# A change to a kernel

A Trainium2 kernel in Tile for eight cores. Each change is traced through the code before it is run; then its result is given, and at the end why.

## The inputs

From the reference program:

~~~python
D_MODEL = 1024
BATCH = 1
SEQ = 2048
DEPTH = 1
N_MIXERS = 2
EPS = 1e-6
ATT_Q_HEADS = 16
ATT_KV_HEADS = 4
ATT_GROUP = ATT_Q_HEADS // ATT_KV_HEADS
ATT_HEAD_DIM = 64
WINDOW = 128
ATT_BLOCK = 128
REL_BUCKETS = 32
REL_MAX_DIST = 128
RET_HEADS = 4
RET_QK_DIM = D_MODEL // RET_HEADS
RET_V_DIM = 2 * RET_QK_DIM
RET_CHUNK = 128
ROPE_BASE = 10000.0
FFN_HIDDEN = -(-8 * D_MODEL // (3 * 256)) * 256
kernel_name = 'hybrid_swa_sink_retention_encoder'
_drawn_inputs = setup_float32
def setup_float32(seed: int = 0) -> dict:
    key = jax.random.key(0)
    ks = jax.random.split(key, 20)
    D = D_MODEL
    n_att = (DEPTH + N_MIXERS - 1) // N_MIXERS
    n_ret = DEPTH // N_MIXERS
    f32 = jnp.float32
    def w(k, shape, fan_in, scale=1.0):
        return jax.random.normal(k, shape, f32) * (scale * fan_in ** -0.5)
    att_qkv_w = (ATT_Q_HEADS + 2 * ATT_KV_HEADS) * ATT_HEAD_DIM
    ret_in_w = 2 * RET_HEADS * RET_QK_DIM + 2 * RET_HEADS * RET_V_DIM
    gam = 1.0 - np.exp(np.linspace(math.log(1 / 32), math.log(1 / 512), RET_HEADS))
    base_logit = jnp.asarray(np.log(gam / (1.0 - gam)), f32)
    return {
        'x': jax.random.normal(ks[0], (BATCH, SEQ, D), f32),
        'c': jax.random.normal(ks[1], (BATCH, D), f32),
        'rel_bias': jax.random.normal(ks[2], (REL_BUCKETS, ATT_Q_HEADS), f32) * 0.5,
        'att_w_qkv': w(ks[3], (n_att, D, att_qkv_w), D),
        'att_w_o': w(ks[4], (n_att, ATT_Q_HEADS * ATT_HEAD_DIM, D), ATT_Q_HEADS * ATT_HEAD_DIM),
        'att_sink': jax.random.normal(ks[5], (n_att, ATT_Q_HEADS), f32),
        'ret_w_in': w(ks[6], (n_ret, D, ret_in_w), D),
        'ret_w_o': w(ks[7], (n_ret, RET_HEADS * RET_V_DIM, D), RET_HEADS * RET_V_DIM),
        'ret_decay_fwd': base_logit[None] + 0.1 * jax.random.normal(ks[8], (n_ret, RET_HEADS), f32),
        'ret_decay_bwd': base_logit[None] + 0.1 * jax.random.normal(ks[9], (n_ret, RET_HEADS), f32),
        'ada_w': w(ks[10], (DEPTH, D, 6 * D), D, 0.5),
        'ada_b': 0.02 * jax.random.normal(ks[11], (DEPTH, 6 * D), f32),
        'mix_norm_pre': 1.0 + 0.05 * jax.random.normal(ks[12], (DEPTH, D), f32),
        'mix_norm_post': 1.0 + 0.05 * jax.random.normal(ks[13], (DEPTH, D), f32),
        'ffn_norm_pre': 1.0 + 0.05 * jax.random.normal(ks[14], (DEPTH, D), f32),
        'ffn_norm_post': 1.0 + 0.05 * jax.random.normal(ks[15], (DEPTH, D), f32),
        'ffn_w_in': w(ks[16], (DEPTH, D, 2 * FFN_HIDDEN), D),
        'ffn_w_out': w(ks[17], (DEPTH, FFN_HIDDEN, D), FFN_HIDDEN),
    }
def setup_float32(seed=0):
    import zlib
    import numpy as np
    out = dict(_drawn_inputs(seed))
    spreads = {}
    factors = {'att_sink': 8.0,
     'mix_norm_pre': 4.959,
     'mix_norm_post': 3.444,
     'ffn_norm_pre': 3.089,
     'ffn_norm_post': 4.093}
    for name, (base, spread) in spreads.items():
        noise = np.random.default_rng([zlib.crc32(name.encode()), seed]).standard_normal(out[name].shape)
        drawn = base * np.exp(spread * noise) if base else spread * noise
        out[name] = __import__('jax').numpy.asarray(drawn.astype(out[name].dtype))
    for name, factor in factors.items():
        out[name] = (out[name] * factor).astype(out[name].dtype)
    return out
def setup_inputs():
    return {k: jnp.asarray(v).astype(jnp.bfloat16) for k, v in setup_float32(0).items()}
~~~

## The kernel

This version passes the check below.

~~~python
import math
from contextlib import ExitStack
import ml_dtypes
import numpy as np
import concourse.bass as bass
from concourse import mybir
from concourse.libnrt import (
    PhysicalAddress,
    get_dma_mask_from_physical,
    logical_to_physical_core_id,
)
from concourse.libnrt import TRN2_NUM_CORES_PER_NODE as NODE
F32 = mybir.dt.float32
BF16 = mybir.dt.bfloat16
F16 = mybir.dt.float16
ALU = mybir.AluOpType
ACTF = mybir.ActivationFunctionType
GROUPS = [list(range(8))]
NEG = -1e30
def input_shard_spec():
    return {}
def _chip(arm):
    me = arm.logical % 8
    return me, [logical_to_physical_core_id(arm.logical - me + r, arm.node_id_4, trn_type="TRN2") for r in range(8)]
def _engines(mask):
    return bin(mask).count("1")
def _bucket_table():
    t = np.zeros((33, 512), np.float32)
    for r in range(512):
        rel = r - 255
        n = abs(rel)
        nb, max_exact = 16, 8
        nf = np.float32(max(n, 1))
        large = max_exact + int(
            np.float32(np.log(nf / np.float32(max_exact))) / np.float32(math.log(128 / max_exact)) * np.float32(nb - max_exact)
        )
        large = min(large, nb - 1)
        t[(nb if rel > 0 else 0) + (n if n < max_exact else large), r] = 1.0
        if n > 128:
            t[32, r] = NEG
    return t
def kernel(tc, ins, outs):
    nc = tc.nc
    x = ins["x"][0]
    out = outs[0][0]
    wqkv = ins["att_w_qkv"][0]
    wo = ins["att_w_o"][0]
    adaw = ins["ada_w"][0]
    win = ins["ffn_w_in"][0]
    wout = ins["ffn_w_out"][0]
    onehot_d = nc.inline_tensor(_bucket_table().astype(ml_dtypes.bfloat16), name="bucket_onehot")
    edge = np.zeros((8, 2), np.float32)
    edge[0, 0] = 8 * NEG
    edge[7, 1] = 8 * NEG
    edge_d = nc.inline_tensor(edge, name="edge_mask")
    ident_d = nc.inline_tensor(np.eye(128, dtype=np.float32), name="ident128")
    pick = np.zeros((8, 4, 128), np.float32)
    for i, r in enumerate((0, 1, 6, 7)):
        pick[r, i, :] = 1.0
    sel_d = nc.inline_tensor(pick, name="gate_rows")
    ones_d = nc.inline_tensor(np.ones((4, 512), ml_dtypes.bfloat16), name="ones")
    pid = nc.partition_id()
    with ExitStack() as es:
        const = es.enter_context(tc.sbuf_pool(name="const", bufs=1))
        wpool = es.enter_context(tc.sbuf_pool(name="wts", bufs=13))
        act = es.enter_context(tc.sbuf_pool(name="act", bufs=1))
        work = es.enter_context(tc.sbuf_pool(name="work", bufs=2))
        dram = es.enter_context(tc.tile_pool(name="dram", bufs=1, space=bass.MemoryType.DRAM))
        psS = es.enter_context(tc.psum_pool(name="psS", bufs=3))
        psT = es.enter_context(tc.psum_pool(name="psT", bufs=2))
        psG = es.enter_context(tc.psum_pool(name="psG", bufs=3))
        E = mybir.EngineType
        order = es.enter_context(ExitStack())
        order.enter_context(tc.manual_schedule(engines={E.PE, E.DVE, E.Activation, E.Pool, E.SP}))
        def b2k(name, dt=BF16):
            return work.tile([128, 1024], dt, name=name, tag="b2k", bufs=5)
        def wtile(name):
            return wpool.tile([128, 4096], BF16, name=name, tag="w")
        aw1 = wtile("aw1")[:, 0:2048].rearrange("p (j n) -> p j n", j=8)
        nc.sync.dma_start(
            out=aw1, in_=adaw[:, bass.ds(pid * 256, 256)].rearrange("(p j) n -> p j n", j=8)
        )
        c_sb = const.tile([128, 8], BF16, name="c_sb")
        nc.scalar.dma_start(out=c_sb[:], in_=ins["c"][0].rearrange("(p j) -> p j", j=8))
        qT = act.tile([128, 4, 2, 2, 256], F16, name="qT")
        rb = const.tile([33, 16], BF16, name="rb")
        nc.vector.memset(rb[32:33, :], 1.0)
        zero = work.tile([128, 384], BF16, name="pts", bufs=3)
        nc.vector.memset(zero[:], 0.0)
        nc.scalar.dma_start(out=rb[0:32, :], in_=ins["rel_bias"][:, :])
        oh = const.tile([33, 512], BF16, name="oh")
        nc.scalar.dma_start(out=oh[:], in_=onehot_d[:, :])
        ident_f = const.tile([128, 128], F32, name="ident_f")
        nc.scalar.dma_start(out=ident_f[:], in_=ident_d[:, :])
        nc.vector.memset(qT[64:128, :, 0, :, :], 0.0)
        nc.vector.memset(qT[0:64, :, 1, :, :], 0.0)
        xs = act.tile([128, 2, 1024], BF16, name="xs")
        nc.sync.dma_start(
            out=xs[:], in_=x[bass.ds(pid * 256, 256), :].rearrange("(t p) d -> p t d", p=128)
        )
        wkv = wtile("wkv")
        wkv_v = wkv[:].rearrange("p (k n) -> p k n", k=8)
        nc.sync.dma_start(
            out=wkv_v[:, :, 0:256], in_=wqkv[:, 1024:1280].rearrange("(k p) n -> p k n", p=128)
        )
        nrow = const.tile([16, 128], BF16, name="nrow")
        nc.scalar.dma_start(out=nrow[0:8, :], in_=ins["mix_norm_pre"][0].rearrange("(k p) -> k p", p=128))
        nc.scalar.dma_start(out=nrow[8:16, :], in_=ins["ffn_norm_pre"][0].rearrange("(k p) -> k p", p=128))
        ab1 = const.tile([1, 256], BF16, name="ab1")
        nc.sync.dma_start(out=ab1[:], in_=ins["ada_b"][0:1, bass.ds(pid * 256, 256)])
        nrd = dram.tile([8, 512], BF16, name="nrd")
        nc.gpsimd.dma_start(out=nrd[0:2, :], in_=ins["mix_norm_post"][0].rearrange("(r n) -> r n", r=2))
        nc.gpsimd.dma_start(out=nrd[2:6, :], in_=ones_d[:, :])
        nc.gpsimd.dma_start(out=nrd[6:8, :], in_=ins["ffn_norm_post"][0].rearrange("(r n) -> r n", r=2))
        one = const.tile([1, 1], F16, name="one")
        nc.vector.memset(one[:], 1.0)
        def keep_warm(n):
            w = psS.tile([128, 384], F32, name="warm", tag="s")
            for _ in range(n):
                nc.tensor.matmul(w[:, 0:256], zero[:, 0:128], zero[:, 0:256], start=True, stop=True)
        mhalf = const.tile([128, 1], F32, name="mhalf")
        nc.vector.memset(mhalf[:], -0.5)
        rx_v = []
        def rstd_of(ssq, name):
            r = work.tile([128, 1], F32, name=name, tag="rstd", bufs=8)
            v = work.tile([128, 1], F32, name=name + "v", tag="rstd", bufs=8)
            nc.vector.tensor_scalar(v[:], ssq, 1024 * 1e-6, None, ALU.add)
            rx_v.append(nc.gpsimd.tensor_tensor(r[:], v[:], mhalf[:], ALU.pow))
            return r
        bvs = const.tile([128, 2, 4, 8], BF16, name="bvs")
        bvd = dram.tile([2, 512, 8], BF16, name="bvd")
        keep_warm(7)
        bvp = psG.tile([128, 4, 16], F32, name="bvp", tag="g")
        for j in range(4):
            nc.tensor.matmul(bvp[:, j, :], oh[:, j * 128 : (j + 1) * 128], rb[:], start=True, stop=True)
        nc.vector.tensor_scalar(bvs[:].rearrange("p t j h -> p j t h"), bvp[:].rearrange("p j (t h) -> p j t h", t=2), 8.0, None, ALU.mult)
        keep_warm(13)
        nc.scalar.dma_start(out=bvd[:].rearrange("t (j p) h -> p t j h", p=128), in_=bvs[:])
        m1s = work.tile([1, 256], F32, name="m1s", tag="f2k", bufs=2)
        m1 = const.tile([8, 256], F32, name="m1")
        with tc.collective(replica_groups=GROUPS, shared_outs=[m1[:]], sems=1) as cc:
            edge_sb = const.tile([128, 2], F32, name="edge_sb")
            nc.gpsimd.dma_start(
                out=edge_sb[:], in_=edge_d[bass.ds(pid, 1), :].rearrange("o n -> (o n)").partition_broadcast(128)
            )
            sink_b = const.tile([128, 16], BF16, name="sink_b")
            nc.gpsimd.dma_start(out=sink_b[:], in_=ins["att_sink"][0].partition_broadcast(128))
            th = const.tile([128, 8], F32, name="th")
            nc.scalar.activation(th[:], c_sb[:], ACTF.Tanh, scale=0.5)
            cu = const.tile([128, 8], F32, name="cu")
            nc.vector.scalar_tensor_tensor(cu[:], th[:], 1.0, c_sb[:], ALU.add, ALU.mult)
            cact = const.tile([128, 8], F16, name="cact")
            nc.vector.tensor_scalar(cact[:], cu[:], 0.5, None, ALU.mult)
            ident16 = const.tile([128, 128], F16, name="ident16")
            m1p = psG.tile([128, 512], F32, name="m1p", tag="g")
            for j in range(8):
                nc.tensor.matmul(m1p[0:1, 0:256], cact[:, j : j + 1], aw1[:, j, :], start=j == 0, stop=False)
            nc.tensor.matmul(m1p[0:1, 0:256], one[:], ab1[:], start=False, stop=True)
            keep_warm(9)
            nc.vector.tensor_copy(ident16[:], ident_f[:])
            ssq = [work.tile([128, 1], F32, name="ssq", bufs=8) for _ in range(2)]
            nc.scalar.activation(b2k("junk")[:], xs[:, 0, :], ACTF.Square, accum_out=ssq[0][:])
            nc.vector.tensor_tensor_reduce(
                b2k("junk")[:], xs[:, 1, :], xs[:, 1, :], 1.0, 0.0, ALU.mult, ALU.add, ssq[1][:]
            )
            m1s_copy = nc.vector.tensor_copy(m1s[:], m1p[0:1, 0:256])
            rx = [rstd_of(ssq[t][:], "rx") for t in range(2)]
            (recv,) = cc.sems
            inc = cc.remote_dma_broadcast_einops(m1[:], m1s[:], remote_sem=recv, repeat="R p f -> S (R p) f")
            cc.wait_inc(recv, inc, acquire=[m1[:]])
        sync_dep = mybir.DependencyInfo(mybir.DependencyClass.Sync, mybir.DependencyReason.DATA)
        bulk = []
        after = []
        def load(out_, in_, mb):
            d = nc.sync.dma_start(out=out_, in_=in_)
            if after:
                tc.add_manual_dep(d.ins, after.pop().ins.name, sync_dep)
            depth = 0.0
            for prev, size in reversed(bulk):
                depth += size
                if depth >= 1.0:
                    tc.add_manual_dep(d.ins, prev.ins.name, sync_dep)
                    break
            bulk.append((d, mb))
        wq = [wtile(f"wq{i}")[:].rearrange("p (k c) -> p k c", k=8) for i in range(2)]
        def load_columns(dst, n, c0):
            load(dst[:, :, n * 256 : (n + 1) * 256], wqkv[:, c0 : c0 + 256].rearrange("(k p) n -> p k n", p=128), 0.5)
        bias = act.tile([128, 5, 2, 128, 8], BF16, name="bias")
        def load_bias(i, j0, t):
            toep = bass.AP(bvd[:].tensor, bvd[:].offset + (t * 512 + j0) * 8, [[8, 128], [1, 1024]])
            load(bias[:, i, t], toep.rearrange("p (k h) -> p k h", h=8), 0.25)
        aw2 = wtile("aw2")[:].rearrange("p (j n) -> p j n", j=8)
        def load_aw2(i):
            load(
                aw2[:, :, i * 256 : (i + 1) * 256],
                adaw[:, bass.ds(pid * 512 + 2048 + i * 256, 256)].rearrange("(p j) n -> p j n", j=8),
                0.5,
            )
        load_columns(wq[0], 0, 0)
        after.append(rx_v[1])
        load_bias(3, 0, 0)
        load_columns(wkv_v, 1, 1280)
        load_bias(1, 256, 0)
        load_bias(2, 128, 0)
        hT = act.tile([128, 8, 256], F16, name="hT", tag="hg0")
        xns = []
        for t in range(2):
            xns.append(b2k("xn", F16))
            nc.vector.tensor_scalar(xns[t][:], xs[:, t, :], rx[t][:], 32.0, ALU.mult, ALU.mult)
        ident = const.tile([128, 128], BF16, name="ident")
        nc.vector.tensor_copy(ident[:], ident_f[:])
        for t in range(2):
            tp = psT.tile([128, 8, 128], F16, name="tp", tag="t")
            for k in range(8):
                nc.tensor.transpose(tp[:, k, :], xns[t][:, k * 128 : (k + 1) * 128], ident16[:])
            dst = hT[:, :, (1 - t) * 128 : (2 - t) * 128]
            if t == 0:
                nc.vector.tensor_copy(dst, tp[:])
            else:
                nc.scalar.copy(dst, tp[:])
        nps = psG.tile([128, 16], BF16, name="nps", tag="g")
        nc.tensor.transpose(nps[:], nrow[:], ident[0:16, 0:16])
        ncol = const.tile([128, 16], F32, name="ncol")
        nc.vector.tensor_copy(ncol[:], nps[:])
        m2s = work.tile([1, 512], F32, name="m2s", tag="f2k", bufs=2)
        def ada2_half(i):
            m2p = psG.tile([128, 512], F32, name="m2p", tag="g")
            for j in range(8):
                nc.tensor.matmul(
                    m2p[0:1, 0:256], cact[:, j : j + 1], aw2[:, j, i * 256 : (i + 1) * 256], start=j == 0, stop=False
                )
                if j == 3:
                    yield
            sl = slice(i * 256, (i + 1) * 256)
            nc.tensor.matmul(m2p[0:1, 0:256], one[:], ab2[:, sl], start=False, stop=True)
            nc.vector.tensor_tensor(m2s[:, sl], m2p[0:1, 0:256], nr[:, sl], ALU.mult)
            yield
        t1 = psG.tile([128, 2, 8], F32, name="t1", tag="g")
        for h in range(2):
            nc.tensor.transpose(t1[:, h, :], m1[:, h * 128 : (h + 1) * 128], ident_f[0:8, 0:8])
        keep_warm(6)
        sh1 = const.tile([128, 8], F32, name="sh1")
        a1 = const.tile([128, 8], F32, name="a1")
        nc.vector.tensor_copy(sh1[:].rearrange("p (r h) -> p r h", h=2), t1[:, :, 0:4].rearrange("p h r -> p r h"))
        nc.vector.scalar_tensor_tensor(
            a1[:].rearrange("p (r h) -> p r h", h=2),
            t1[:, :, 4:8].rearrange("p h r -> p r h"),
            1.0,
            ncol[:, 0:8].rearrange("p (r h) -> p r h", h=2),
            ALU.add,
            ALU.mult,
        )
        for k in range(8):
            if k in (2, 5):
                nc.scalar.activation(
                    hT[:, k, :], hT[:, k, :], ACTF.Identity, bias=sh1[:, k : k + 1], scale=a1[:, k : k + 1]
                )
            else:
                nc.vector.tensor_scalar(
                    hT[:, k, :], hT[:, k, :], a1[:, k : k + 1], sh1[:, k : k + 1], ALU.mult, ALU.add
                )
        flip = const.tile([128, 128], BF16, name="flip")
        nc.vector.tensor_copy(flip[:], ident_f[:, ::-1])
        nsink = const.tile([128, 16], F32, name="nsink")
        nc.vector.tensor_scalar(nsink[:], sink_b[:], -1.0, None, ALU.mult)
        kT = act.tile([128, 4, 4, 128], F16, name="kT")
        vv = act.tile([128, 4, 256], F16, name="vv")
        for pr in range(2):
            ps = psG.tile([128, 256], F32, name="psk", tag="g")
            for k in range(8):
                nc.tensor.matmul(
                    ps[:], wkv_v[:, k, pr * 128 : (pr + 1) * 128], hT[:, k, :], start=k == 0, stop=k == 7
                )
            for n in range(2):
                src = ps[n * 64 : n * 64 + 64, :].rearrange("p (t n) -> p t n", t=2)
                for half in (slice(0, 64), slice(64, 128)):
                    if pr == 0:
                        k_copy = nc.vector.tensor_copy(kT[half, 1:3, pr * 2 + n, :], src)
                    else:
                        k_copy = nc.scalar.copy(kT[half, 1:3, pr * 2 + n, :], src)
        after.append(k_copy)
        def q_proj(n):
            ps = psG.tile([128, 2, 256], F32, name="psq", tag="g")
            w = wq[n // 2]
            for u in range(2):
                c0 = (n % 2) * 256 + u * 128
                for k in range(8):
                    nc.tensor.matmul(ps[:, u, :], w[:, k, c0 : c0 + 128], hT[:, k, :], start=k == 0, stop=k == 7)
                    if k % 4 == 3 and (u, k) != (1, 7):
                        yield
            nc.vector.tensor_copy(qT[0:64, n, 0, :, :], ps[0:64, :, ::-1])
            nc.scalar.copy(qT[64:128, n, 1, :, :], ps[64:128, :, ::-1])
            yield
        for _ in q_proj(0):
            pass
        nc.vector.tensor_scalar(bias[:, 0, 0], bias[:, 3, 0], edge_sb[:, 0:1], None, ALU.add)
        for u in range(2):
            ps = psG.tile([128, 256], F32, name="psv", tag="g")
            for k in range(8):
                nc.tensor.matmul(
                    ps[:],
                    hT[:, k, u * 128 : (u + 1) * 128],
                    wkv_v[:, k, 256:512],
                    start=k == 0,
                    stop=k == 7,
                )
            nc.scalar.copy(vv[:, 1 + u, :], ps[:])
        load_columns(wq[0], 1, 256)
        load_columns(wq[1], 0, 512)
        for i, j0 in ((3, 0), (1, 256), (2, 128)):
            load_bias(i, j0, 1)
        load_columns(wq[1], 1, 768)
        for i in range(2):
            load_aw2(i)
        sel = const.tile([8, 4, 128], F32, name="sel")
        nc.sync.dma_start(out=sel[:], in_=sel_d[:, :, :])
        ab2 = const.tile([1, 512], BF16, name="ab2")
        nc.sync.dma_start(out=ab2[:], in_=ins["ada_b"][0:1, bass.ds(pid * 512 + 2048, 512)])
        nr = const.tile([1, 512], BF16, name="nr")
        nc.sync.dma_start(out=nr[:], in_=nrd[bass.ds(pid, 1), :])
        wot = []
        for i in range(2):
            t = wtile(f"wo{i}")
            for k in range(2):
                r0 = i * 512 + k * 256
                load(
                    t[:, k * 2048 : (k + 1) * 2048].rearrange("p (k n) -> p k n", k=2),
                    wo[r0 : r0 + 256, :].rearrange("(k p) n -> p k n", p=128),
                    0.5,
                )
            wot.append(t)
        with tc.collective(
            replica_groups=GROUPS,
            shared_outs=[t[:, d] for t in (kT, vv) for d in (0, 3)],
            sems=4,
            alternate_barrier_sems=True,
        ) as cc:
            for arm in tc.SwitchCoreId([mybir.EngineType.Pool], n=512):
                me, phys = _chip(arm)
                prev, here, nxt = phys[(me + 7) % 8], phys[me], phys[(me + 1) % 8]
                for t, i0 in ((kT, 0), (vv, 2)):
                    for src, dst, to, i in ((1, 0, nxt, 0), (2, 3, prev, 1)):
                        pa = PhysicalAddress.from_phys(to)
                        cc.remote_dma(
                            t[:, dst],
                            t[:, src],
                            remote_sem=cc.sems[i0 + i],
                            pid=pa.pnc,
                            routing_id=pa.rid,
                            dma_engine_mask=get_dma_mask_from_physical(here, to),
                        )
                    for dst, frm, i in ((0, prev, 0), (3, nxt, 1)):
                        cc.wait_inc(
                            cc.sems[i0 + i], _engines(get_dma_mask_from_physical(frm, here)), acquire=[t[:, dst]]
                        )
        for i, j, e in ((0, 3, 0), (4, 1, 1)):
            nc.gpsimd.tensor_scalar(bias[:, i, 1], bias[:, j, 1], edge_sb[:, e : e + 1], None, ALU.add)
        nc.gpsimd.tensor_scalar(bias[:, 4, 0], bias[:, 1, 0], edge_sb[:, 1:2], None, ALU.add)
        wit, wut = [None] * 11, []
        def load_ffn():
            for f in range(11):
                t = wtile(f"wi{f}")
                v = t[:].rearrange("p (k s n) -> p k s n", k=8, s=2)
                for s in range(2):
                    c0 = s * 2816 + f * 256
                    load(v[:, :, s, :], win[:, c0 : c0 + 256].rearrange("(k p) n -> p k n", p=128), 0.5)
                wit[f] = t
            for i in range(6):
                n = 4 if i < 5 else 2
                t = wtile(f"wu{i}")
                for k in range(n // 2):
                    r0 = i * 512 + k * 256
                    load(
                        t[:, k * 2048 : (k + 1) * 2048].rearrange("p (k n) -> p k n", k=2),
                        wout[r0 : r0 + 256, :].rearrange("(k p) n -> p k n", p=128),
                        0.5,
                    )
                wut.append(t)
        m2 = const.tile([8, 512], F32, name="m2")
        sh2 = const.tile([128, 8], F32, name="sh2")
        a2 = const.tile([128, 8], F32, name="a2")
        G = [act.tile([128, 1024], F32, name=f"G{i}") for i in range(2)]
        def ada2_send():
            for i in range(2):
                yield from ada2_half(i)
            with tc.collective(replica_groups=GROUPS, shared_outs=[m2[:]], sems=1) as cc:
                (recv,) = cc.sems
                inc = cc.remote_dma_broadcast_einops(m2[:], m2s[:], remote_sem=recv, repeat="R p f -> S (R p) f")
                cc.wait_inc(recv, inc, acquire=[m2[:]])
            yield
        def ada2_use():
            for i in range(4):
                ps = psG.tile([128, 512], F32, name="psg", tag="g")
                nc.tensor.matmul(ps[:], sel[:, i, :], m2[:], start=True, stop=True)
                nc.scalar.mul(G[i // 2][:, (i % 2) * 512 : (i % 2) * 512 + 512], ps[:], 32.0)
                yield
        def ada2_columns():
            t2 = psG.tile([128, 4, 8], F32, name="t2", tag="g")
            for q in range(4):
                nc.tensor.transpose(t2[:, q, :], m2[:, q * 128 : (q + 1) * 128], ident_f[0:8, 0:8])
            nc.vector.tensor_copy(
                sh2[:].rearrange("p (r q) -> p r q", q=4), t2[:, :, 2:4].rearrange("p q r -> p r q")
            )
            nc.vector.scalar_tensor_tensor(
                a2[:].rearrange("p (r q) -> p r q", q=4),
                t2[:, :, 4:6].rearrange("p q r -> p r q"),
                1.0,
                ncol[:, 8:16].rearrange("p (r q) -> p r q", q=4),
                ALU.add,
                ALU.mult,
            )
        aT = [act.tile([128, 8, 128], BF16, name=f"aT{b}", tag=f"ah{b}") for b in range(2)]
        def attention(b):
            nmax = work.tile([128, 16], F32, name="nmax")
            ssum = work.tile([128, 16], F32, name="ssum")
            an = b2k("an")[:].rearrange("p (h d) -> p h d", h=16)
            ps, ptss, pvs, ess = {}, {}, {}, {}
            def scores(i):
                h, n = i, i // 4
                s = psS.tile([128, 384], F32, name="s", tag="s")
                nc.tensor.matmul(
                    s[:].rearrange("p (j k) -> p j k", j=3),
                    qT[:, n, i % 2, i % 4 // 2, b * 128 : (b + 1) * 128],
                    kT[:, b : b + 3, n, :],
                    start=True,
                    stop=True,
                )
                nc.vector.tensor_tensor_reduce(
                    s[:].rearrange("p (j k) -> p j k", j=3),
                    s[:].rearrange("p (j k) -> p j k", j=3),
                    bias[:, 2 * b : 2 * b + 3, h // 8, :, h % 8],
                    -0.125,
                    nsink[:, h : h + 1],
                    ALU.add,
                    ALU.min,
                    nmax[:, h : h + 1],
                )
                p = work.tile([128, 384], BF16, name="p", bufs=5)
                nc.scalar.activation(
                    p[:], s[:], ACTF.Exp, bias=nmax[:, h : h + 1], scale=-1.0, accum_out=ssum[:, h : h + 1]
                )
                ps[i] = p
            def turn(i):
                p = ps.pop(i)
                pt = psT.tile([128, 3, 128], BF16, name="pt", tag="t")
                for j in range(3):
                    nc.tensor.transpose(pt[:, j, :], p[:, j * 128 : (j + 1) * 128], ident[:])
                pts = work.tile([128, 3, 128], BF16, name="pts", bufs=3)
                if i % 2 == 0:
                    nc.vector.tensor_copy(pts[:], pt[:])
                else:
                    nc.scalar.copy(pts[:], pt[:])
                ptss[i] = pts
            def sinks(pr):
                hs = slice(pr * 8, pr * 8 + 8)
                ess[pr] = work.tile([128, 8], F32, name="es")
                nc.vector.tensor_tensor(ess[pr][:], nmax[:, hs], nsink[:, hs], ALU.subtract)
                nc.scalar.activation(ess[pr][:], ess[pr][:], ACTF.Exp)
            def weigh(i):
                pr, d0 = i // 8, i // 4 * 64
                if i % 8 == 0:
                    pvs[pr] = psG.tile([128, 8, 64], F32, name="pv", tag="g")
                pts = ptss.pop(i)
                for j in range(3):
                    nc.tensor.matmul(
                        pvs[pr][:, i % 8, :],
                        pts[:, j, :],
                        vv[:, b + j, d0 : d0 + 64],
                        start=j == 0,
                        stop=j == 2,
                    )
                if i % 8 == 7:
                    hs = slice(pr * 8, pr * 8 + 8)
                    es_ = ess.pop(pr)
                    nc.vector.tensor_tensor(es_[:], es_[:], ssum[:, hs], ALU.add)
                    rin = work.tile([128, 8], F32, name="rin")
                    nc.vector.reciprocal(rin[:], es_[:])
                    nc.vector.tensor_tensor(
                        an[:, hs, :], pvs[pr][:], rin[:].unsqueeze(2).to_broadcast([128, 8, 64]), ALU.mult
                    )
            for i in range(16 + 6):
                if i < 16:
                    scores(i)
                if 0 <= i - 3 < 16:
                    turn(i - 3)
                if i in (9, 17):
                    sinks(i // 8 - 1)
                if 0 <= i - 5 < 16:
                    weigh(i - 5)
                if i == 21:
                    at = psT.tile([128, 8, 128], BF16, name="at", tag="t")
                    for k in range(8):
                        nc.tensor.transpose(
                            at[:, k, :], an[:, 2 * k : 2 * k + 2, :].rearrange("p a d -> p (a d)"), flip[:]
                        )
                    nc.vector.tensor_copy(aT[b][:, 0:4, :], at[:, 0:4, :])
                    nc.scalar.copy(aT[b][:, 4:8, :], at[:, 4:8, :])
                yield
        def ssq_half(sq, ps, i):
            junk = b2k("junk")
            nc.scalar.activation(junk[:, 0:512], ps[:], ACTF.Square, accum_out=sq[:, i : i + 1])
        def rstd_of_halves(sq, name):
            r = work.tile([128, 1], F32, name=name, tag="rstd", bufs=8)
            v = work.tile([128, 1], F32, name=name + "v", tag="rstd", bufs=8)
            nc.vector.scalar_tensor_tensor(v[:], sq[:, 0:1], 1024 * 1e-6, sq[:, 1:2], ALU.add, ALU.add)
            nc.gpsimd.tensor_tensor(r[:], v[:], mhalf[:], ALU.pow)
            return r
        x2 = [act.tile([128, 1024], F32, name=f"x2_{b}") for b in range(2)]
        h2T, gT = [None, None], [None, None]
        def attn_out(b):
            sq = work.tile([128, 2], F32, name="sq", bufs=4)
            tmp = []
            for i in range(2):
                ps = psG.tile([128, 512], F32, name="pso", tag="g")
                sl = slice(i * 512, (i + 1) * 512)
                for k in range(8):
                    wv = wot[k // 4][:].rearrange("p (k n) -> p k n", k=4)
                    nc.tensor.matmul(ps[:], aT[b][:, k, :], wv[:, k % 4, sl], start=k == 0, stop=k == 7)
                    if k in (1, 3, 5):
                        yield
                ssq_half(sq, ps, i)
                nc.vector.tensor_tensor(x2[b][:, sl], ps[:], G[0][:, sl], ALU.mult)
                yield
            r = rstd_of_halves(sq, "ro")
            yield
            sq = work.tile([128, 2], F32, name="sq", bufs=4)
            for i in range(2):
                sl = slice(i * 512, (i + 1) * 512)
                nc.vector.scalar_tensor_tensor(x2[b][:, sl], x2[b][:, sl], r[:], xs[:, b, sl], ALU.mult, ALU.add)
                junk = b2k("junk")
                nc.scalar.activation(junk[:, 0:512], x2[b][:, sl], ACTF.Square, accum_out=sq[:, i : i + 1])
            yield
            r = rstd_of_halves(sq, "r2")
            yield
            xn = b2k("xn", F16)
            for i in range(2):
                sl = slice(i * 512, (i + 1) * 512)
                nc.vector.tensor_scalar(xn[:, sl], x2[b][:, sl], r[:], 32.0, ALU.mult, ALU.mult)
            yield
            h2T[b] = act.tile([128, 8, 128], BF16, name=f"h2T{b}", tag=f"ah{b}")
            for half in range(2):
                tp = psT.tile([128, 4, 128], F16, name="tp", tag="t")
                for j in range(4):
                    k = half * 4 + j
                    nc.tensor.transpose(tp[:, j, :], xn[:, k * 128 : (k + 1) * 128], ident16[:])
                for j in range(4):
                    k = half * 4 + j
                    dst = h2T[b][:, k, :]
                    if half == 0:
                        nc.vector.tensor_scalar(
                            dst, tp[:, j, :], a2[:, k : k + 1], sh2[:, k : k + 1], ALU.mult, ALU.add
                        )
                    else:
                        nc.scalar.activation(
                            dst, tp[:, j, :], ACTF.Identity, bias=sh2[:, k : k + 1], scale=a2[:, k : k + 1]
                        )
            yield
        def ffn_in(b):
            gT[b] = act.tile([128, 22, 128], BF16, name=f"gT{b}", tag=f"hg{b}")
            for f in range(11):
                v = wit[f][:].rearrange("p (k s n) -> p k s n", k=8, s=2)
                ps = psG.tile([128, 4, 128], F32, name="psf", tag="g")
                for m in range(4):
                    for k in range(8):
                        nc.tensor.matmul(
                            ps[:, m, :],
                            v[:, k, m // 2, (m % 2) * 128 : (m % 2) * 128 + 128],
                            h2T[b][:, k, :],
                            start=k == 0,
                            stop=k == 7,
                        )
                    if m < 3:
                        yield
                t = work.tile([128, 2, 128], F32, name="tanh", bufs=2)
                nc.scalar.activation(t[:], ps[:, 0:2, :], ACTF.Tanh, scale=0.5)
                u = work.tile([128, 2, 128], F32, name="u", bufs=1)
                nc.vector.scalar_tensor_tensor(u[:], t[:], 1.0, ps[:, 0:2, :], ALU.add, ALU.mult)
                nc.vector.scalar_tensor_tensor(
                    gT[b][:, 2 * f : 2 * f + 2, :], u[:], 0.5, ps[:, 2:4, :], ALU.mult, ALU.mult
                )
                yield
        mine = [None, None]
        def ffn_out(b):
            sq = work.tile([128, 2], F32, name="sq", bufs=4)
            mine[b] = b2k(f"mine{b}")
            tmp = []
            for i in range(2):
                ps = psG.tile([128, 512], F32, name="psy", tag="g")
                sl = slice(i * 512, (i + 1) * 512)
                for k in range(22):
                    n = 4 if k < 20 else 2
                    wv = wut[k // 4][:, : n * 1024].rearrange("p (k n) -> p k n", k=n)
                    nc.tensor.matmul(ps[:], gT[b][:, k, :], wv[:, k % 4, sl], start=k == 0, stop=k == 21)
                ssq_half(sq, ps, i)
                t = work.tile([128, 512], F32, name="tmp", tag="f2k", bufs=2)
                nc.vector.tensor_tensor(t[:], ps[:], G[1][:, sl], ALU.mult)
                tmp.append(t)
            r = rstd_of_halves(sq, "ry")
            for i in range(2):
                sl = slice(i * 512, (i + 1) * 512)
                nc.vector.scalar_tensor_tensor(mine[b][:, sl], tmp[i][:], r[:], x2[b][:, sl], ALU.mult, ALU.add)
        def gather(b):
            ev = [wtile(f"ev{b}{i}") for i in range(2)]
            rows = out.rearrange("(r t p) d -> t r p d", r=8, t=2)[b]
            def slot(r, n=1):
                return ev[r // 4][:, (r % 4) * 1024 : (r % 4 + n) * 1024]
            with tc.collective(
                replica_groups=GROUPS, shared_outs=[e[:] for e in ev], sems=4, alternate_barrier_sems=True
            ) as cc:
                ffn_out(b)
                for arm in tc.SwitchCoreId([mybir.EngineType.Pool, mybir.EngineType.SP], n=512):
                    me, phys = _chip(arm)
                    root = PhysicalAddress.from_phys(phys[0])
                    masks = [get_dma_mask_from_physical(p, phys[0]) for p in phys]
                    if me:
                        cc.remote_dma(
                            slot(me),
                            mine[b][:],
                            remote_sem=cc.sems[me // 2],
                            pid=root.pnc,
                            routing_id=root.rid,
                            dma_engine_mask=masks[me],
                        )
                    else:
                        nc.sync.dma_start(out=rows[0], in_=mine[b][:])
                        cc.wait_entry_barrier(synchronizes=[e[:] for e in ev])
                        for p in range(4):
                            r0, n = (1, 1) if p == 0 else (2 * p, 2)
                            cc.wait_inc(cc.sems[p], sum(map(_engines, masks[r0 : r0 + n])), acquire=[slot(r0, n)])
                            nc.sync.dma_start(
                                out=rows[r0 : r0 + n].rearrange("r p d -> p r d"),
                                in_=slot(r0, n).rearrange("p (r d) -> p r d", r=n),
                            )
        def run(gen, n):
            return [next(gen, done) for _ in range(n)][-1] is done
        def finish(gen):
            for _ in gen:
                pass
        done = object()
        at0, at1 = attention(0), attention(1)
        o0, o1 = attn_out(0), attn_out(1)
        f0, f1 = ffn_in(0), ffn_in(1)
        q1, q2, q3, m2g = q_proj(1), q_proj(2), q_proj(3), ada2_send()
        g2g = ada2_use()
        run(q1, 1)
        run(at0, 3)
        finish(q1)
        load_ffn()
        for g in (q2, q3, m2g):
            for i in range(4):
                run(at0, 1)
                run(g, 1)
        run(at0, 1)
        for i in range(5):
            run(at0, 1)
            if i % 2 == 0:
                run(at1, 1)
        finish(m2g)
        run(g2g, 2)
        finish(at0)
        for i in range(8):
            run(o0, 1)
            if i % 2:
                run(at1, 1)
        run(g2g, 2)
        ada2_columns()
        while not run(o0, 1):
            run(at1, 1)
        for f in range(44):
            run(f0, 1)
            if f % 2:
                run(at1, 1)
            if f > 20 and (f < 28 or f % 2):
                run(o1, 1)
        finish(f0)
        finish(o1)
        finish(f1)
        gather(0)
        gather(1)
~~~

## The check

Each version is built for the chip and then run in the instruction-level simulator with its race detector on. The run must end, and the outputs must be finite and agree with the reference within bounds. A version can fail by a data race, a semaphore race, a deadlock, NaN or inf, wrong values, a read of memory that it has not written, or a refusal by the build. The simulator fills memory that was never written with NaN and refuses most reads of bytes that still belong to an earlier tile. Tile gives a tile its slot at its first write; tiles of one tag take their slots in the order in which the code first writes them, while other ready work may be reordered; a deadlock over slots is found when the kernel is built. The race detector takes semaphore waits and drains, with what follows from them, as order. Queue order serves between TensorE's matmuls and transposes, except in the row-tile case below; on another engine it does not order a compute instruction's write after an earlier compute instruction's read, whatever the distance. It also counts as data races, when nothing orders them, two engines on one PSUM bank and 32-partition quadrant, reads included; two matmuls from different row tiles of one tiling mode into one bank and quadrant; and two Pool instructions in which different Q7 cores both read or both write the same 16 partitions, the cores being counted from each operand's start partition. A wait on an engine's compute instruction covers its earlier compute instructions. Most reads of SBUF or PSUM bytes last written under another tensor's name are refused, padding included.

## Change 1, to the kernel above

~~~diff
--- before.py
+++ after.py
@@ -94,6 +94,8 @@
         nc.scalar.dma_start(out=ident_f[:], in_=ident_d[:, :])
         nc.vector.memset(qT[64:128, :, 0, :, :], 0.0)
         nc.vector.memset(qT[0:64, :, 1, :, :], 0.0)
+        ab1 = const.tile([1, 256], BF16, name="ab1")
+        nc.sync.dma_start(out=ab1[:], in_=ins["ada_b"][0:1, bass.ds(pid * 256, 256)])
         xs = act.tile([128, 2, 1024], BF16, name="xs")
         nc.sync.dma_start(
             out=xs[:], in_=x[bass.ds(pid * 256, 256), :].rearrange("(t p) d -> p t d", p=128)
@@ -106,8 +108,6 @@
         nrow = const.tile([16, 128], BF16, name="nrow")
         nc.scalar.dma_start(out=nrow[0:8, :], in_=ins["mix_norm_pre"][0].rearrange("(k p) -> k p", p=128))
         nc.scalar.dma_start(out=nrow[8:16, :], in_=ins["ffn_norm_pre"][0].rearrange("(k p) -> k p", p=128))
-        ab1 = const.tile([1, 256], BF16, name="ab1")
-        nc.sync.dma_start(out=ab1[:], in_=ins["ada_b"][0:1, bass.ds(pid * 256, 256)])
         nrd = dram.tile([8, 512], BF16, name="nrd")
         nc.gpsimd.dma_start(out=nrd[0:2, :], in_=ins["mix_norm_post"][0].rearrange("(r n) -> r n", r=2))
         nc.gpsimd.dma_start(out=nrd[2:6, :], in_=ones_d[:, :])
@@ -309,9 +309,9 @@
         load_columns(wq[1], 0, 512)
         for i, j0 in ((3, 0), (1, 256), (2, 128)):
             load_bias(i, j0, 1)
-        load_columns(wq[1], 1, 768)
         for i in range(2):
             load_aw2(i)
+        load_columns(wq[1], 1, 768)
         sel = const.tile([8, 4, 128], F32, name="sel")
         nc.sync.dma_start(out=sel[:], in_=sel_d[:, :, :])
         ab2 = const.tile([1, 512], BF16, name="ab2")
@@ -642,35 +642,35 @@
         f0, f1 = ffn_in(0), ffn_in(1)
         q1, q2, q3, m2g = q_proj(1), q_proj(2), q_proj(3), ada2_send()
         g2g = ada2_use()
-        run(q1, 1)
         run(at0, 3)
         finish(q1)
         load_ffn()
-        for g in (q2, q3, m2g):
-            for i in range(4):
+        for g, k in ((q2, 1), (m2g, 1), (q3, 2)):
+            for i in range(4 // k):
                 run(at0, 1)
-                run(g, 1)
+                run(g, k)
+        run(m2g, 1)
+        run(at0, 3)
+        run(at1, 1)
         run(at0, 1)
-        for i in range(5):
-            run(at0, 1)
-            if i % 2 == 0:
-                run(at1, 1)
-        finish(m2g)
+        run(at1, 1)
+        run(at0, 4)
         run(g2g, 2)
+        ada2_columns()
         finish(at0)
         for i in range(8):
             run(o0, 1)
             if i % 2:
                 run(at1, 1)
-        run(g2g, 2)
-        ada2_columns()
-        while not run(o0, 1):
+        for i in range(3):
+            run(o0, 1)
             run(at1, 1)
+        finish(o0)
         for f in range(44):
             run(f0, 1)
-            if f % 2:
-                run(at1, 1)
-            if f > 20 and (f < 28 or f % 2):
+            if f == 2 or f == 4:
+                run(g2g, 1)
+            if run(at1, 1) and (f < 24 or f % 2):
                 run(o1, 1)
         finish(f0)
         finish(o1)
~~~

### Trace

1. The hunks in order.
 - Hunk 1: `ab1` and its SP load move ahead of `xs` and `wkv`; pool const, [1, 256] BF16.
 - Hunk 2: the old place of `ab1` is removed.
 - Hunk 3: `load_columns(wq[1], 1, 768)` moves behind the two `load_aw2` calls; tag "w" and the `bulk` chain.
 - Hunk 4: the emission order of `q1`, `q2`, `q3`, `m2g`, `at0`, `at1`, `g2g`, `ada2_columns`, `o0`, `o1` and `f0`; this touches qT, m2, a2, sh2, G and tags "s", "t", "g", "p", "pts".

2. `ab1`. It is still written whole, 256 elements, by one SP DMA, and its reader `nc.tensor.matmul(m1p[0:1, 0:256], one[:], ab1[:], ...)` comes much later in the code. The tile has its own tag in a bufs=1 pool, so no slot order changes. Its size is unchanged. The move closes here.

3. Order of the weight loads. Does a "w" tile get a different slot order? `wq[1]` is first written by `load_columns(wq[1], 0, 512)`, which still precedes both `load_aw2` calls. First writes therefore remain wq1, aw2, wo0, wo1. In `load`, `depth` reaches 1.0 after two 0.5 entries, and every edge points to a DMA earlier in the same list, so no cycle arises. `after` was consumed by an earlier load (`load_columns(wq[0], 1, 256)`), which is not moved. The order is sound.

4. Yield counts needed for hunk 4.
 - `attention` yields once per i, 22 in all, with `scores(i)` first in each trip.
 - `q_proj` yields at (u,k) = (0,3), (0,7), (1,3), and once more after the two qT copies: 4 in all, the copies lying inside the fourth `next`.
 - `ada2_send` yields 2 per half and once after its collective: 5.
 - `ada2_use` yields 4, `attn_out` 13, `ffn_in` 44.

5. The new trips by hand.
 - `run(at0, 3)` emits i = 0, 1, 2; their n = `i // 4` = 0, written by `for _ in q_proj(0)`.
 - `finish(q1)` writes qT n=1 before i = 4.
 - (q2, 1): four trips, at0 i = 3, 4, 5, 6, with q2's four steps; qT n=2 is written after i = 6.
 - (m2g, 1): four trips, at0 i = 7, 8, 9, 10; i = 8 is the first to need n=2, which is present.
 - (q3, 2): `range(4 // 2)` gives two trips. Trip one is at0 i = 11 (n=2), then q3 steps 1 and 2. Trip two is at0 i = 12, and only then q3 steps 3 and 4.

6. Does i = 12 read qT n=3 before it exists? `h, n = i, i // 4` gives n = 3. The operand is `qT[:, n, i % 2, i % 4 // 2, b * 128 : (b + 1) * 128]`, that is qT[:, 3, 0, 0, 0:128] on all 128 partitions. The writer of partitions 0 to 63 is `nc.vector.tensor_copy(qT[0:64, n, 0, :, :], ps[0:64, :, ::-1])` in q3's fourth step, emitted after `scores(12)`.

7. Could another write cover those bytes? `nc.vector.memset(qT[64:128, :, 0, :, :], 0.0)` covers only the upper half of variant 0. `nc.vector.memset(qT[0:64, :, 1, :, :], 0.0)` covers variant 1. Neither touches qT[0:64, 3, 0]. Could a dependency move the copy ahead? Dependencies follow the traced order, and `manual_schedule` names PE and DVE, so the later copy becomes a write after this read. The matmul consumes 64 partitions of unwritten qT, which the simulator holds as NaN. In the earlier code the q3 loop was paired with i = 7 to 10, so n=3 was ready before i = 12.

8. Would a slot deadlock over tag "g" stop the build first? First writes run psq1, psq2, pv at i = 5, m2p half 0 after i = 7, m2p half 1 after i = 9, psq3 after i = 11. At psq3 the slot of pv is still live, since `weigh(7)` comes at i = 12. Would psq3 have to take that slot? Slots come from a free pool, and m2p half 0 was evacuated by `nc.vector.tensor_tensor(m2s[:, sl], ...)` after i = 8, so a slot is free. At i = 13 the second pv can take the first pv's slot. No cycle is found there.

9. The later drive. `run(m2g, 1)` emits the collective that fills m2, ahead of `run(g2g, 2)` and `ada2_columns()`. G[0] is whole after two g2g steps, before o0. At `ada2_columns`, the second pv of at0 is live with psg and t2: three tiles, and the last two are evacuated without later PE work. a2 and sh2 exist before o0's h2T.

10. Tail. At1 emits i = 0 and 1 among at0's steps, 2 to 5 in the o0 loop, 6 to 8 in the next three trips, then 9 to 21 over f = 0 to 12. `run(at1, 1)` is first true at f = 13, so o1 starts after aT[1] is written at f = 12. O1 runs at f = 13 to 23 and then odd f, ending before `finish(o1)`. G[1] is complete at f = 4, ahead of `ffn_out`.

11. "p" with bufs=5: after at0 i = 15, tiles 13, 14 and 15 wait for `turn`; at1 i = 0 makes four. At0 i = 16 adds none and turns 13, and at1 i = 1 again gives four. That fits.

12. Forecast. The certain fault is `scores(12)` of `at0`, whose matmul reads qT[0:64, 3, 0, 0, 0:128] before any instruction has written it, on every schedule. It should be met as a read of never-written memory. If the run were judged only by values, the same read would surface as NaN in the scores. No race, slot cycle or refusal was found that would come earlier.

Verdict before the run: it reads memory that it has not written, or goes out of bounds (chance of passing: 3 in 100).

### Result

The version read memory that it had not written, or went out of bounds.

~~~text
concourse.bass_interp.WorkerFailure: Worker process crashed during simulation: 1 (exit code 1), 2 (exit code 1), 3 (exit code 1), 4 (exit code 1), 5 (exit code 1), 6 (exit code 1), 7 (exit code 1), 8 (exit code 1)
Worker 1 raised RuntimeError: Attempt to read data for sbuf tensor qT_130 (id: 8) accessed memory that's partially uninitialized
(The other workers' errors are in this exception's `raised`, and on stderr.)
~~~

## Trying a fix

Steps 5 to 7 found it: `qT_130` is `qT`, and `scores(12)` reads the n=3 rows before q3's fourth step writes them. The `(q3, 2)` pairing set it off. Running `g` before `at0` in each trip finishes q3 before i = 12 and leaves later counts unchanged.

~~~diff
--- before.py
+++ after.py
@@ -648,6 +648,6 @@
         for g, k in ((q2, 1), (m2g, 1), (q3, 2)):
             for i in range(4 // k):
+                run(g, k)
                 run(at0, 1)
-                run(g, k)
         run(m2g, 1)
         run(at0, 3)
~~~

q2 ends before i = 6 and q3 before i = 12, so every head finds its queries written. For tag "g", psq3 begins before i = 11 with pv live, but both m2p tiles are evacuated before i = 10, so slots are free. Everything after the loop keeps its order, and the "p" count of four stands. A race or slot cycle in the later drive, hidden by the early stop, is the remaining risk. Chance of passing: 87 in 100.

The patched version passed the check.

The run confirms that q3 stands whole before i = 12, and that the order then passes to the end; it was not run on a chip. The patch cures the fault rather than quieting the check, and later counts stay as the change set them. It also moves q2's and m2g's steps ahead of their `at0` trips, though only q3 needed that swap. No other printed place shows the slip. The change's hunks passed together, so none is proven alone.

## Why change 1 failed

The deciding rule is that dependencies follow emission order: a copy emitted after a read becomes a write after it, and cannot feed it. Before the change, q3's four steps were paired with i = 7 to 10, so its copies stood ahead of the first head that needs n = 3.

A chip would be harmed by the code's own order (not run): head 12 of block 0 would multiply whatever SBUF held.

The trace in hindsight. Steps 5 to 7 decided it, and their counts hold. The result settles the doubt left in step 12, an uninitialized read rather than NaN.

One step is false. Step 9 says "the second pv of at0 is live with psg and t2". In the failing order `at0` has emitted i = 0 to 20 before `run(g2g, 2)` (13 + 3 + 1 + 4 = 21 trips), and `weigh(15)`, after whose matmuls that pv is evacuated, is emitted at i = 20. Its last read thus precedes both psg tiles and t2. The conclusion of no cycle is unaffected, and the patched version keeps the same count there.

To carry over. When a change re-pairs generators that write and read slices of one buffer, list for each reader trip the index it needs and check that the writer's final step, the one holding the copy, is emitted before that read; within one trip, the order of the two `run` calls decides.
